# Two-layer transformer trunk with HGRN, RWKV and GLA mixers

A Trainium2 kernel in Tile, and a series of changes to it. Each change is traced through the code, then its result is given.

The kernel carries 536 token columns (16 meta, 512 prompt, 8 sample) through feed-forward blocks, an even mixer that joins HGRN and RWKV scans, and an odd GLA mixer. Each weight block that `unit` takes is loaded into `raw` and split into `whi` and `wlo`; TensorE accumulates three products per step into PSUM banks, and VectorE empties them. The residual `X['x']` is written to DRAM by `leave` before a mixer and read back by `enter`, so that the mixer can use its SBUF space. Python generators such as `waves`, `hgrn_thread` and `rsample` are stepped in turn to interleave independent work in program order. Tile derives all semaphores from the tile accesses in that order, and each tag's `bufs` limits how many of its tiles are live.

## The inputs

The reference program's inputs, by name, type and shape:

~~~text
x_prompt: float32 [1, 512, 1024]
x_sample: float32 [8, 1, 1024]
state_hgrn: float32 [1, 8, 4, 128, 128]
state_rwkv: float32 [1, 8, 8, 64, 64]
state_rwkv_shift: float32 [1, 8, 1792]
state_gla: float32 [1, 8, 4, 128, 256]
meta_tokens: float32 [16, 1024]
norm_ffn1: float32 [2, 1024]
ffn1_gate: float32 [2, 1024, 2816]
ffn1_up: float32 [2, 1024, 2816]
ffn1_down: float32 [2, 2816, 1024]
norm_mix: float32 [2, 1024]
even_w_in: float32 [1, 1024, 3840]
hgrn_lb: float32 [1, 512]
hgrn_norm: float32 [1, 512]
rwkv_mu: float32 [1, 1792]
rwkv_w0: float32 [1, 512]
rwkv_w2: float32 [1, 64, 512]
rwkv_a0: float32 [1, 512]
rwkv_a2: float32 [1, 64, 512]
rwkv_g2: float32 [1, 128, 512]
rwkv_kk: float32 [1, 512]
rwkv_ka: float32 [1, 512]
rwkv_rk: float32 [1, 512]
rwkv_ln_w: float32 [1, 512]
rwkv_ln_b: float32 [1, 512]
even_w_out: float32 [1, 1024, 1024]
odd_w_in: float32 [1, 1024, 3088]
gla_gate_up: float32 [1, 16, 512]
gla_gate_b: float32 [1, 512]
gla_norm: float32 [1, 256]
odd_w_out: float32 [1, 1024, 1024]
norm_ffn2: float32 [2, 1024]
ffn2_gate: float32 [2, 1024, 2816]
ffn2_up: float32 [2, 1024, 2816]
ffn2_down: float32 [2, 2816, 1024]
final_norm: float32 [1024]
~~~

## The kernel

This version passes the check below. Parts that the changes do not touch are left out, as marked.

~~~python
import math
from contextlib import ExitStack, contextmanager
from itertools import chain
import numpy as np
import concourse.bass as bass
import concourse.tile as tile
from concourse import mybir
from concourse._compat import with_exitstack
F32 = mybir.dt.float32
F32R = mybir.dt.float32r
U8 = mybir.dt.uint8
AF = mybir.ActivationFunctionType
ALU = mybir.AluOpType
AX = mybir.AxisListType
T = 536
TP = 528
PARTS = [(0, 272), (272, 536)]
NM = 16
NB = 8
D = 1024
NK = 8
DFF = 2816
FT = 22
EPS = 1e-6
GN_EPS = 64e-5
DECAY_C = math.exp(-0.5)
CHUNKS = [(0, 16)] + [(16 + 64 * j, 64) for j in range(8)]
LEVELS = [1, 2, 4, 8, 16, 32, 64]
VECS = [
# ... lines 30 to 34 left out
VROW = {}
# ... lines 36 to 38 left out
    _r += _c
NVEC = _r
NT = 6
NBD = 4
HRATE = 0.5
OSTEP = 5
ORATE = 0.45
WPRIO = 60
RS = 6
CF_ID, CF_ONE, CF_BONE, CF_MG, CF_II, CF_RM, CF_END = 0, 128, 256, 384, 896, 1152, 1688
CU_R, CU_G, CU_END = 0, 6 * 256, 6 * 256 + 8 * 128
def const_arrays():
    p = np.arange(128)
    h, t = p // 64, p % 64
    same = h[:, None] == h[None, :]
    row, col = t[:, None], t[None, :]
    eye = np.eye(128, dtype=np.float32)
    cf = np.zeros((128, CF_END), np.float32)
    cf[:, CF_ID:CF_ID + 128] = eye
    cf[:, CF_ONE:CF_ONE + 128] = 1.0
    cf[:, CF_BONE:CF_BONE + 128] = same
    up_strict = same & (row < col)
    up_incl = row <= np.arange(64)[None, :]
    cf[:, CF_MG:CF_MG + 512] = np.concatenate(
        [same & (col < row), up_strict, up_incl, up_strict, up_incl], axis=1)
    cf[:, CF_II:CF_II + 256] = np.concatenate([eye, eye], axis=1)
    rm = np.ones((T,), np.float32)
    for c0, _ in CHUNKS:
        rm[c0] = 0.0
    rm[TP:] = 0.0
    cf[:, CF_RM:CF_RM + T] = rm[None, :]
    cu = np.zeros((128, CU_END), np.float32)
    for i, b in enumerate(LEVELS[:6]):
        low = same & (row // (2 * b) == col // (2 * b)) & ((row // b) % 2 == 1) & ((col // b) % 2 == 0)
        cu[:, CU_R + 256 * i:CU_R + 256 * i + 256] = np.concatenate([low, low.T], axis=1)
    s, u = p[:, None], p[None, :]
    cu[:, CU_G:CU_G + 128] = s == u
    for i, b in enumerate(LEVELS):
        m = (s // (2 * b) == u // (2 * b)) & ((u // b) % 2 == 1) & ((s // b) % 2 == 0)
        cu[:, CU_G + 128 * (i + 1):CU_G + 128 * (i + 2)] = m
    return cf, cu
@with_exitstack
def trunk(ctx, tc, A, O):
    nc = tc.nc
    P = 128
    cnt = [0]
    def til(pool, shape, tag, dt=F32, bufs=None):
        cnt[0] += 1
        kw = {} if bufs is None else {"bufs": bufs}
        return pool.tile(shape, dt, tag=tag, name=f"{tag}_{cnt[0]}", **kw)
    cst = ctx.enter_context(tc.tile_pool(name="cst", bufs=1))
    act = ctx.enter_context(tc.tile_pool(name="act", bufs=1))
    wpool = ctx.enter_context(tc.tile_pool(name="wpool", bufs=3))
    dram = ctx.enter_context(tc.tile_pool(name="dram", bufs=2, space=bass.MemoryType.DRAM))
    rings = {}
    @contextmanager
    def psum(**sizes):
        with ExitStack() as es:
            for tag, n in sizes.items():
                rings[tag] = es.enter_context(tc.tile_pool(name=f"ps{tag}", bufs=n, space=bass.MemoryType.PSUM))
            yield
    def bank(tag="m"):
        return til(rings[tag], [P, 512], tag)
# ... lines 102 to 113 left out
    def vec(name, i):
        r = VROW[name] + i
        return vcol[:, r:r + 1]
    def wide(lhsT, rhs, fn, parts=PARTS, tag="m"):
        for a, b in parts:
            ps = bank(tag)
            nc.tensor.matmul(ps[:, :b - a], lhsT, rhs[:, a:b], start=True, stop=True)
            fn(ps[:, :b - a], slice(a, b))
    X = {}
    npool = ctx.enter_context(tc.tile_pool(name="npool", bufs=1))
    def sum_to_rstd(acc, scale, lhs, out):
        def fn(ps, sl):
            nc.scalar.activation(out[:, sl], ps, AF.Sqrt, bias=epst[:, 0:1], scale=scale)
            nc.vector.reciprocal(out[:, sl], out[:, sl])
        wide(lhs, acc, fn)
    def squares(tiles):
        acc = None
        for ap in tiles:
            if acc is None:
                acc = til(npool, [P, T], "acc")
                nc.scalar.activation(acc, ap, AF.Square)
            else:
                sq = til(npool, [P, T], "sq")
                nc.scalar.activation(sq, ap, AF.Square)
                nc.vector.tensor_add(acc, acc, sq)
        return acc
    def norm_split(name, l, sl=slice(0, T)):
        for k in range(NK):
            g = vec(name, 8 * l + k)
            x = X['x'][:, k, sl]
            nc.scalar.activation(hh[:, k, sl], x, AF.Copy, scale=g)
            nc.vector.scalar_tensor_tensor(hl[:, k, sl], x, g, hh[:, k, sl].bitcast(F32), ALU.mult, ALU.subtract)
    def late(make):
        made = []
        def get():
            if not made:
                made.append(make())
            return made[0]
        return get
    def norm_rstd():
        acc = squares([X['x'][:, k] for k in range(NK)])
        def make():
            rstd = til(npool, [P, T], "rstd", bufs=2)
            sum_to_rstd(acc, 1.0 / D, ones, rstd)
            return rstd
        return late(make)
    def norm_in(name, l):
        norm_split(name, l)
        return norm_rstd()
    def unit(w, r0, c0, nk):
        raw = til(wpool, [P, NK, P], "raw", bufs=2)
        hi = til(wpool, [P, NK, P], "whi", F32R, bufs=2)
        lo = til(wpool, [P, NK, P], "wlo", F32R, bufs=2)
        nc.sync.dma_start(raw[:, :nk], w[r0:r0 + nk * P, c0:c0 + P].rearrange("(k p) m -> p k m", p=P))
        with tc.high_priority(WPRIO):
            nc.scalar.copy(hi[:, :nk], raw[:, :nk])
            nc.vector.tensor_sub(lo[:, :nk], raw[:, :nk], hi[:, :nk].bitcast(F32))
        return hi, lo
    def dense(u, nk, rh, rl, fn, parts=PARTS):
        hi, lo = u
        for a, b in parts:
            ps = bank("d")
            o = ps[:, :b - a]
            for k in range(nk):
                h, l = rh(k)[:, a:b], rl(k)[:, a:b]
                nc.tensor.matmul(o, hi[:, k], h, start=(k == 0), stop=False)
                nc.tensor.matmul(o, hi[:, k], l, start=False, stop=False)
                nc.tensor.matmul(o, lo[:, k], h, start=False, stop=(k == nk - 1))
            fn(o, slice(a, b))
    def proj(w, c0, fn, parts=PARTS, u=None):
        dense(u or unit(w, 0, c0, NK), NK, lambda k: hh[:, k], lambda k: hl[:, k], fn, parts)
    def pair(items, rstd):
        us = [u or unit(w, 0, c0, NK) for w, c0, _, u in items]
        outs = []
        for part in PARTS:
            for u, (_, _, fn, _) in zip(us, items):
                dense(u, NK, lambda k: hh[:, k], lambda k: hl[:, k],
                      lambda ps, sl, fn=fn: outs.append((fn, ps, sl)), [part])
                rstd()
        for fn, ps, sl in outs:
            fn(ps, sl)
    def scaled(out, rstd):
        return lambda ps, sl: nc.vector.tensor_mul(out[:, sl], ps, rstd()[:, sl])
    def ffn(l, pre, rstd, first=None, done=None, start=None):
        wg, wu, wd = A[f"{pre}_gate"][l], A[f"{pre}_up"][l], A[f"{pre}_down"][l]
        with tc.tile_pool(name="ffn", bufs=2) as fp:
            for k0, k1 in ((0, 8), (8, 16), (16, 22)):
                hid = []
                for j in range(k0, k1):
                    g = til(fp, [P, T], "g")
                    uu = til(fp, [P, T], "uu")
                    s = til(fp, [P, T], "s")
                    if j == 0:
                        us = first or (None, None)
                        pair([(wg, 0, scaled(g, rstd), us[0]), (wu, 0, scaled(uu, rstd), us[1])], rstd)
                        if start is not None:
                            start()
                        nc.scalar.activation(s, g, AF.Silu)
                    else:
                        proj(wg, 128 * j, scaled(g, rstd))
                        nc.scalar.activation(s, g, AF.Silu)
                        proj(wu, 128 * j, scaled(uu, rstd))
                    nc.vector.tensor_mul(s, s, uu)
                    fh = til(fp, [P, T], "fh", F32R, bufs=12)
                    fl = til(fp, [P, T], "fl", F32R, bufs=12)
                    nc.scalar.copy(fh, s)
                    nc.vector.tensor_sub(fl, s, fh.bitcast(F32))
                    hid.append((fh, fl))
                nk = k1 - k0
                fin = done is not None and k1 == FT
                for parts in ([PARTS[:1], PARTS[1:]] if fin else [PARTS]):
                    for m in range(NK):
                        def add(ps, sl, xv=X['x'][:, m]):
                            nc.vector.scalar_tensor_tensor(xv[:, sl], ps, 0.5, xv[:, sl], ALU.mult, ALU.add)
                        dense(unit(wd, 128 * k0, 128 * m, nk), nk, lambda k: hid[k][0], lambda k: hid[k][1], add,
                              parts)
                        if fin:
                            done(m, parts[0])
    def mix_out(w, part):
        for m in range(NK):
            xv = X['x'][:, m]
            proj(w, 128 * m, lambda ps, sl: nc.vector.tensor_add(xv[:, sl], ps, xv[:, sl]), [part])
            yield
    def gla_core(hp, q, k, f, vs, emit_o, s_out, hb):
        nv = len(vs)
        W = 128 * nv
        acc = til(hp, [P, 4, P], "acc", bufs=hb)
        accm = til(hp, [NM, NM], "accm", bufs=hb)
        dt_ = til(hp, [P, T], "dlev", bufs=hb)
        def scores(level):
            g = bank().rearrange("p (c t) -> p c t", c=4)
            for c in range(4):
                c0 = NM + 128 * c
                nc.tensor.matmul(g[:, c], k[:, c0:c0 + P], q[:, c0:c0 + P], start=True, stop=True)
            mk = cu[:, CU_G + P * level:CU_G + P * level + P]
            if level == 0:
                nc.vector.memset(acc, 0.0)
# ... lines 251 to 257 left out
        scores(0)
        yield
        nc.vector.tensor_mul(q[:, 0:TP], q[:, 0:TP], f[:, 0:TP])
        dcur, off = f[:, 0:TP], 0
        for li, b in enumerate(LEVELS):
            scores(li + 1)
            lo = 0 if b <= 8 else NM
            n = (TP - lo) // (2 * b)
            dv2 = (dcur if b <= 8 else dcur[:, -2 * n:]).rearrange("p (n w) -> p n w", w=2)
# ... lines 267 to 295 left out
        S = [None]
# ... lines 297 to 321 left out
    def gla_step(hp, q, k, f, vs, emit_o, st_in, st_out, hb, nb):
        nv = len(vs)
        W = 128 * nv
# ... lines 325 to 333 left out
        for b0 in range(0, NB, nb):
# ... lines 335 to 344 left out
            for b in range(nb):
                for i in range(nv):
                    c = NB * i + b0 + b
                    nc.tensor.matmul(po[:, c:c + 1], st[:, b, 128 * i:128 * i + 128],
                                     q[:, TP + b0 + b:TP + b0 + b + 1], start=True, stop=True)
            yield
        for i in range(nv):
            emit_o(i, po[:, NB * i:NB * i + NB], slice(TP, T))
    def even_mixer(rstd, xd, left):
        w_in = A["even_w_in"][0]
        c0 = 2048
        right = ExitStack()
        mx = right.enter_context(tc.tile_pool(name="mx", bufs=1, side="right"))
        g2 = til(mx, [P, 512], "g2")
        lg = til(mx, [P, T], "lg")
        shl = til(mx, [P, 14, 9], "shl")
        R = [dict(sl=til(mx, [P, 4, T], f"sl{p}"), r=til(mx, [P, T], f"r{p}"), wc=til(mx, [P, 9], f"wc{p}"),
                  ws=til(mx, [P, NB], f"ws{p}"))
             for p in range(4)]
        oa = [til(mx, [P, T], f"oa{h}") for h in range(4)]
        nc.scalar.dma_start(g2, A["rwkv_g2"][0])
        he = ExitStack()
        hp = he.enter_context(tc.tile_pool(name="hp", bufs=1))
        th = hgrn_thread(hp, rstd, w_in, oa)
        with psum(d=4, m=4):
            with tc.tile_pool(name="etmp", bufs=1, side="right") as tmp:
                rwkv_in(tmp, rstd, w_in, c0, g2, lg, shl, R, th)
        with psum(d=2, m=2, w=4):
            pb = right.enter_context(tc.tile_pool(name="pb", bufs=1, side="right"))
            ts = chain(*(rsample(R[p], p, lambda i: til(npool, [P, T], ("acc", "sq")[i])) for p in range(4)))
            tw = waves(pb, R)
            state = {"h": True}
            late = None
            credit = 0.0
            def late_steps():
                hgrn_norm(oa)
                yield
                for p in range(4):
                    yield from rpost(pb, p, R[p], g2, lg, 0)
            xp = None
            n = 0
            for w in tw:
                n += 1
                if n % RS == 0:
                    next(ts, None)
                if state["h"]:
                    credit += HRATE
                    while credit >= 1.0 and state["h"]:
                        credit -= 1.0
                        if next(th, None) is None:
                            state["h"] = False
                            he.close()
                            xp = left.enter_context(tc.tile_pool(name="xp1", bufs=1))
                            enter(xp, xd)
                elif w >= 6:
                    if late is None:
                        late = late_steps()
                    next(late, None)
            if state["h"]:
                for _ in th:
                    pass
                he.close()
                xp = left.enter_context(tc.tile_pool(name="xp1", bufs=1))
                enter(xp, xd)
            for _ in ts:
                pass
            if late is None:
                late = late_steps()
            for _ in late:
                pass
            for p in (0, 2):
                gens = [rpost(pb, i, R[i], g2, lg, 1) for i in (p, p + 1)]
                while gens:
                    gens = [g for g in gens if next(g, 0) is None]
            for part in PARTS:
                for _ in mix_out(A["even_w_out"][0], part):
                    pass
                norm_split("norm_ffn2", 0, slice(*part))
        right.close()
    def hgrn_norm(oa):
        acc = squares(oa)
        ro = til(npool, [P, T], "rstd", bufs=2)
        sum_to_rstd(acc, 1.0 / 512, ones, ro)
        for k in range(4):
            nc.vector.tensor_mul(oa[k], oa[k], ro)
            gcol = vec("hgrn_norm", k)
            nc.scalar.activation(hh[:, k], oa[k], AF.Copy, scale=gcol)
            nc.vector.scalar_tensor_tensor(hl[:, k], oa[k], gcol, hh[:, k].bitcast(F32), ALU.mult, ALU.subtract)
    def hgrn_thread(hp, rstd, w_in, oa):
        lb = til(hp, [P, 4], "lb")
        oml = til(hp, [P, 4], "oml")
        l4 = vcol[:, VROW["hgrn_lb"]:VROW["hgrn_lb"] + 4]
        pe = til(hp, [P, 4], "pe")
        nc.vector.tensor_sub(pe, l4, l4)
        nc.scalar.activation(pe, pe, AF.Exp)
        rs = til(hp, [P, 4], "rs")
        nc.vector.reciprocal(rs, pe)
        nc.vector.tensor_mul(pe, pe, rs)
        nc.vector.tensor_sub(lb, pe, pe)
        nc.vector.tensor_scalar(oml, lb, -1.0, 1.0, ALU.mult, ALU.add)
        for h in range(4):
            q = til(hp, [P, T], "hq")
            proj(w_in, 128 * h, lambda ps, sl: nc.vector.scalar_tensor_tensor(
                q[:, sl], ps, 128.0 ** -0.5, rstd()[:, sl], ALU.mult, ALU.mult))
# ... lines 449 to 467 left out
            def emit_o(i, ps, sl):
                nc.vector.tensor_mul(oa[h][:, sl], ps, oa[h][:, sl])
# ... lines 470 to 474 left out
    def rwkv_in(tmp, rstd, w_in, c0, g2, lg, shl, R, th):
        def tt():
            return til(tmp, [P, T], "t", bufs=NT)
# ... lines 478 to 481 left out
        def shift_in():
            pb = til(tmp, [P, T + 1], "pb", bufs=2)
            nc.gpsimd.memset(pb[:, 0:1], 0.0)
            return pb
        def shifted(m, out, pb=None):
            if pb is None:
                pb = shift_in()
                proj(w_in, c0 + 128 * m, scaled(pb[:, 1:T + 1], rstd))
            nc.scalar.copy(shl[:, m], pb[:, TP:T + 1])
            df = tt()
            nc.gpsimd.tensor_sub(df[:, 0:TP], pb[:, 0:TP], pb[:, 1:TP + 1])
            nc.gpsimd.tensor_sub(df[:, TP:T], shp[:, m], pb[:, TP + 1:T + 1])
            nc.vector.scalar_tensor_tensor(out, df, vec("rwkv_mu", m), pb[:, 1:T + 1], ALU.mult, ALU.add)
        def rows_in(p):
            Q = R[p]
            shifted(p, Q["r"])
            shifted(4 + p, Q["sl"][:, 1])
            shifted(8 + p, Q["sl"][:, 2])
        def prep(p):
            Q = R[p]
# ... lines 502 to 585 left out
        def vec3(i):
            return buf(i)[:, :512].rearrange("p (b j) -> p b j", b=NB)
        def bc(i):
            t = vec3(1)
            for h in range(2):
                src = dr[h, i].rearrange("b j -> (b j)").partition_broadcast(64)
                nc.sync.dma_start(t[64 * h:64 * h + 64].rearrange("p b j -> p (b j)"), src)
            return t
# ... lines 594 to 615 left out
    def waves(pool, R):
# ... lines 617 to 622 left out
        S = [None, None]
        sfin = []
        def stage_g(d, ci, U):
# ... lines 626 to 630 left out
            for i in range(2):
                Q = R[2 * d + i]
# ... lines 633 to 651 left out
        def lmask(li):
            return cu[:, CU_R + 256 * li:CU_R + 256 * li + 256].unsqueeze(1).to_broadcast([P, 2, 256])
        def lev_t(U):
            pt = bank("w")
            U["t1"] = til(pool, [P, 2, P], "t1", bufs=2)
            for i in range(2):
                nc.tensor.matmul(pt[:, 128 * i:128 * i + 128], U["gm"][:, i, 128:256], U["xx"][:, i, 0:128],
                                 start=True, stop=True)
            nc.scalar.copy(U["t1"], pt[:, 0:256].rearrange("p (u c) -> p u c", u=2))
        def lev_d(U, li, last):
            pd = bank("w").rearrange("p (u c) -> p u c", u=2)
            xx, t1 = U["xx"], U["t1"]
            for i in range(2):
                if not last:
                    nc.tensor.matmul(pd[:, i, 0:128], xx[:, i, 128:256], t1[:, i], start=True, stop=True)
                nc.tensor.matmul(pd[:, i, 128:256], t1[:, i], xx[:, i, 128:256], start=True, stop=True)
            sl = slice(128, 256) if last else slice(0, 256)
            nc.vector.copy_predicated(xx[:, :, sl], lmask(li)[:, :, sl], pd[:, :, sl])
        def st_p(d, ci, U):
            pp = bank("w")
            first = S[d] is None
            for i in range(2):
                o = pp[:, 128 * i:128 * i + 128]
                nc.tensor.matmul(o, U["gm"][:, i, 320:448], U["tm"][:, i, 256:384], start=True, stop=first)
                if not first:
                    nc.tensor.matmul(o, U["bd"][i][:, 384:512], S[d][:, i], start=False, stop=True)
            U["pp"] = til(pool, [P, 2, P], "pp", bufs=2)
            nc.scalar.copy(U["pp"], pp[:, 0:256].rearrange("p (u c) -> p u c", u=2))
        def st_sa(d, ci, U):
            ps = bank("w")
            for i in range(2):
                nc.tensor.matmul(ps[:, 128 * i:128 * i + 128], U["xx"][:, i, 128:256], U["pp"][:, i],
                                 start=True, stop=True)
            U["sa"] = til(pool, [P, 2, P], "sa", bufs=2)
            nc.scalar.copy(U["sa"], ps[:, 0:256].rearrange("p (u c) -> p u c", u=2))
# ... lines 687 to 702 left out
        def st_y(d, ci, U):
# ... lines 704 to 706 left out
            for i in range(2):
                Q = R[2 * d + i]
# ... lines 709 to 716 left out
        for w in range(10):
            A_, B_ = [], []
            cur = None
            if w < 9:
                cur = [dict(), dict()]
                nl = 6 if CHUNKS[w][1] == 64 else 4
                for d in range(2):
                    A_.append(lambda d=d: stage_g(d, w, cur[d]))
                for li in range(1, nl):
                    for d in range(2):
                        A_.append(lambda d=d: lev_t(cur[d]))
                    for d in range(2):
                        A_.append(lambda d=d, li=li: lev_d(cur[d], li, li == nl - 1))
            if prev is not None:
                for fn in (st_p, st_sa, st_s, st_y):
                    for d in range(2):
                        B_.append(lambda d=d, fn=fn: fn(d, w - 1, prev[d]))
            if B_ and A_:
                order = [B_[0], B_[1], A_[0], B_[2], B_[3], B_[4], B_[5], B_[6], A_[1], B_[7]] + A_[2:]
            else:
                order = B_ + A_
            for fn in order:
                fn()
                yield w
            prev = cur
        for d in range(2):
            for i in range(2):
                p = 2 * d + i
                ps = bank("w")
                nc.tensor.transpose(ps[:, :P], S[d][:, i], ident)
                so = til(pool, [P, 64], "so", bufs=2)
                for h in range(2):
                    nc.scalar.copy(so[64 * h:64 * h + 64], ps[64 * h:64 * h + 64, 64 * h:64 * h + 64])
                nc.sync.dma_start(O["rwkv_prompt"][0, 0, 2 * p:2 * p + 2].rearrange("h i j -> (h i) j"), so)
    def rpost(pool, p, Q, g2, lg, part):
        a, b = PARTS[part]
        n = b - a
        r, k, v, y = (z[:, a:b] for z in (Q["r"], Q["sl"][:, 1], Q["sl"][:, 2], Q["sl"][:, 3]))
        def tt():
            return til(pool, [P, 272], "t", bufs=4)[:, :n]
        def over(lhsT, rhs, fn):
            wide(lhsT, rhs, lambda ps, sl: fn(ps), [(0, n)], "w")
        yc = tt()
        over(bones, y, lambda ps: nc.vector.scalar_tensor_tensor(yc, ps, -1.0 / 64, y, ALU.mult, ALU.add))
        yield
        sq = tt()
        nc.scalar.activation(sq, yc, AF.Square)
        over(bones, sq, lambda ps: nc.scalar.activation(y, ps, AF.Sqrt, bias=epst[:, 1:2], scale=1.0 / 64))
        yield
        nc.vector.reciprocal(y, y)
        nc.vector.scalar_tensor_tensor(r, r, vec("rwkv_rk", p), k, ALU.mult, ALU.mult)
        over(bones, r, lambda ps: nc.vector.tensor_mul(sq, ps, v))
        nc.vector.tensor_mul(yc, yc, y)
        yield
        nc.vector.tensor_scalar(yc, yc, vec("rwkv_ln_w", p), vec("rwkv_ln_b", p), ALU.mult, ALU.add)
        nc.vector.tensor_add(yc, yc, sq)
        over(g2[:, 128 * p:128 * p + 128], lg[:, a:b], lambda ps: nc.vector.tensor_mul(yc, ps, yc))
        nc.scalar.copy(hh[:, 4 + p, a:b], yc)
        nc.vector.tensor_sub(hl[:, 4 + p, a:b], yc, hh[:, 4 + p, a:b].bitcast(F32))
    def odd_mixer(rstd, xd, left):
        w_in = A["odd_w_in"][0]
        with ExitStack() as es:
            mx = es.enter_context(tc.tile_pool(name="gx", bufs=1, side="right"))
            hp = es.enter_context(tc.tile_pool(name="gp", bufs=1, side="right"))
            es.enter_context(psum(d=3, m=5))
            oall = til(mx, [P, NK, T], "goall")
            gup = til(mx, [16, 512], "gup")
            nc.scalar.dma_start(gup, A["gla_gate_up"][0])
            gd = til(mx, [P, T], "gd")
            def gproj(h):
                q = til(mx, [P, T], "hq", bufs=4)
                def qscaled(ps, sl):
                    nc.vector.scalar_tensor_tensor(q[:, sl], ps, 128.0 ** -0.5, rstd()[:, sl], ALU.mult, ALU.mult)
                if h == 0:
                    pair([(w_in, 2048, scaled(gd, rstd), None), (w_in, 0, qscaled, None)], rstd)
                else:
                    proj(w_in, 128 * h, qscaled)
                yield 1
                f = til(mx, [P, T], "hf", bufs=4)
                e = til(mx, [P, T], "og", bufs=2)
                gb = vec("gla_gate_b", h)
                def gate(ps, sl):
                    nc.scalar.activation(e[:, sl], ps, AF.Abs, bias=gb)
                    nc.vector.tensor_scalar(f[:, sl], ps, gb, 0.0, ALU.add, ALU.min)
                wide(gup[:, 128 * h:128 * h + 128], gd[0:16], gate)
                nc.scalar.activation(e, e, AF.Exp, scale=-1.0)
                nc.scalar.activation(e, e, AF.Ln, bias=1.0)
                nc.vector.tensor_sub(f, f, e)
                nc.scalar.activation(f, f, AF.Exp, scale=1.0 / 16.0)
                k = til(mx, [P, T], "hk", bufs=4)
                proj(w_in, 512 + 128 * h, scaled(k, rstd))
                yield 1
                vs = []
                for i in range(2):
                    v = til(mx, [P, T], f"hv{i}", bufs=4)
                    proj(w_in, 1024 + 256 * h + 128 * i, scaled(v, rstd))
                    vs.append(v)
                    yield 1
                H[h] = q, k, f, vs
            def gcore(h):
                q, k, f, vs = H[h]
                def emit_o(i, ps, sl):
                    nc.scalar.copy(oall[:, 2 * h + i, sl], ps)
                return (gla_step(hp, q, k, f, vs, emit_o, A["state_gla"][0, :, h], O["gla_sample"][0, :, h], 2, 2),
                        gla_core(hp, q, k, f, vs, emit_o, O["gla_prompt"][0, 0, h], 2))
            sog = {}
            def gates(hs):
                for h in hs:
                    for i in range(2):
                        og = til(mx, [P, T], "og", bufs=2)
                        proj(w_in, 2064 + 256 * h + 128 * i, scaled(og, rstd))
                        s = til(mx, [P, T], "sog", bufs=8)
                        nc.scalar.activation(s, og, AF.Silu)
                        sog[2 * h + i] = s
                        yield 1
            def gpost(h, part):
                sl = slice(*part)
                n = part[1] - part[0]
                sq = [til(mx, [P, 272], "gsq", bufs=4)[:, :n] for _ in range(2)]
                for i in range(2):
                    nc.scalar.activation(sq[i], oall[:, 2 * h + i, sl], AF.Square)
# ... lines 838 to 842 left out
                for i in range(2):
# ... lines 844 to 846 left out
                    nc.vector.scalar_tensor_tensor(o, o, vec("gla_norm", i), sog[k][:, sl], ALU.mult, ALU.mult)
            def split(h, part):
                sl = slice(*part)
                for k in (2 * h, 2 * h + 1):
                    nc.scalar.copy(hh[:, k, sl], oall[:, k, sl])
                    nc.vector.tensor_sub(hl[:, k, sl], oall[:, k, sl], hh[:, k, sl].bitcast(F32))
            def drain(*gens):
                gens = list(gens)
                while gens:
                    gens = [g for g in gens if next(g, "end") != "end"]
            H = {}
            drain(gproj(0))
            fill = chain(gproj(1), gproj(2), gproj(3), gates([0, 1, 2, 3]))
            live = {}
            credit = 0.0
            done = 0
            t = 0
            while done < 4:
                if t % OSTEP == 0 and t // OSTEP < 4:
                    h = t // OSTEP
                    while h not in H:
                        next(fill)
                    live[h] = list(gcore(h))
                for h in list(live):
                    live[h] = [g for g in live[h] if next(g, "end") != "end"]
                    if not live[h]:
                        del live[h]
                        done += 1
                        if done == 4:
                            for _ in fill:
                                pass
                        while 2 * h + 1 not in sog:
                            next(fill)
                        for part in PARTS:
                            gpost(h, part)
                            if done == 4:
                                for g in range(4):
                                    split(g, part)
                credit += ORATE
                while credit >= 1.0:
                    credit -= 1.0
                    next(fill, None)
                t += 1
        xp = left.enter_context(tc.tile_pool(name="xp2", bufs=1))
        enter(xp, xd)
        with psum(d=4, m=4):
            for part in PARTS:
                for _ in mix_out(A["odd_w_out"][0], part):
                    pass
                norm_split("norm_ffn2", 1, slice(*part))
    def leave(left):
        xd = til(dram, [P, NK, T], "xd", bufs=2)
        nc.sync.dma_start(xd, X['x'])
        left.close()
        return xd
    def enter(xp, xd):
        X['x'] = til(xp, [P, NK, T], "xT")
        nc.sync.dma_start(X['x'], xd)
    def load(ld):
        nc.sync.dma_start(cf[:, 0:256], A["cf"][:, 0:256])
        vrow = til(ld, [P, P], "vrow")
        vin = til(ld, [16, P], "vin")
        nc.scalar.dma_start(vin, A["norm_ffn1"].rearrange("l (r c) -> (l r) c", c=P))
        us = []
        xrows = []
        for j in range(5):
            n = 128 if j < 4 else 24
            xr = til(ld, [P, D], "xr", bufs=5)
            if j == 0:
                nc.sync.dma_start(xr[0:16], A["meta_tokens"])
                nc.sync.dma_start(xr[16:128], A["x_prompt"][0, 0:112])
            elif j < 4:
                nc.sync.dma_start(xr, A["x_prompt"][0, 128 * j - 16:128 * j + 112])
            else:
                nc.sync.dma_start(xr[0:16], A["x_prompt"][0, 496:512])
                nc.sync.dma_start(xr[16:24], A["x_sample"].rearrange("b o d -> (b o) d"))
            xrows.append((xr, n))
            if j == 2:
                us.append(unit(A["ffn1_gate"][0], 0, 0, NK))
        us.append(unit(A["ffn1_up"][0], 0, 0, NK))
        nc.vector.memset(epst[:, 0:1], EPS)
        nc.vector.memset(epst[:, 1:2], GN_EPS)
        ss = til(ld, [P, 5], "ss")
        nc.vector.memset(ss, 1.0)
        def columns(rows, r0, n):
            pv = bank()
            nc.tensor.transpose(pv[:, :n], rows[0:n], ident[0:n, 0:n])
            nc.scalar.copy(vcol[:, r0:r0 + n], pv[:, :n])
        columns(vin, 0, 16)
        for j, (xr, n) in enumerate(xrows):
            for g in range(2):
# ... lines 938 to 943 left out
                if g == 0:
                    nc.scalar.copy(dst, ptv[:, :, :n])
                else:
                    nc.vector.tensor_copy(dst, ptv[:, :, :n])
            if j == 2:
                norm_split("norm_ffn1", 0, slice(*PARTS[0]))
        norm_split("norm_ffn1", 0, slice(*PARTS[1]))
        for j, (xr, n) in enumerate(xrows):
            sq = til(ld, [P, D], "sqr", bufs=2)
            nc.scalar.activation(sq[0:n], xr[0:n], AF.Square, accum_out=ss[0:n, j:j + 1])
        def make():
            nc.scalar.activation(ss, ss, AF.Sqrt, bias=epst[:, 0:1], scale=1.0 / D)
            nc.vector.reciprocal(ss, ss)
            rstd = til(npool, [P, T], "rstd", bufs=2)
            for j, (xr, n) in enumerate(xrows):
                rb = til(ld, [P, P], "rb", bufs=2)
                nc.vector.tensor_copy(rb[0:n], ss[0:n, j:j + 1].to_broadcast([n, P]))
                pr = bank()
                nc.tensor.matmul(pr[:, :n], rb[0:n], ident[0:n, 0:n], start=True, stop=True)
                nc.scalar.copy(rstd[:, 128 * j:128 * j + n], pr[:, :n])
            return rstd
        def rest():
            nc.scalar.dma_start(cf[:, 256:CF_END], A["cf"][:, 256:CF_END])
            for name, rows in VECS[1:]:
                r = VROW[name] - 16
                src = A[name]
                if len(src.shape) == 1:
                    v2 = src.rearrange("(r c) -> r c", c=P)
                else:
                    v2 = src.rearrange("l (r c) -> (l r) c", c=P)
                nc.sync.dma_start(vrow[r:r + rows], v2)
            columns(vrow, 16, NVEC - 16)
            cus = til(ld, [P, CU_END], "cus")
            nc.scalar.dma_start(cus, A["cu"])
            nc.vector.tensor_copy(cu, cus)
        return us, late(make), rest
    left = ExitStack()
    xp = left.enter_context(tc.tile_pool(name="xp0", bufs=1))
    X['x'] = til(xp, [P, NK, T], "xT")
    with psum(d=4, m=4):
        with tc.tile_pool(name="ld", bufs=1, side="right") as ld:
            first, rstd, rest = load(ld)
            ffn(0, "ffn1", rstd, first, start=rest)
        rstd = norm_in("norm_mix", 0)
        xd = leave(left)
    even_mixer(rstd, xd, left)
    with psum(d=4, m=4):
        ffn(0, "ffn2", norm_rstd())
        ffn(1, "ffn1", norm_in("norm_ffn1", 1))
        rstd = norm_in("norm_mix", 1)
        xd = leave(left)
    odd_mixer(rstd, xd, left)
    with psum(d=4, m=4):
        with tc.tile_pool(name="fin", bufs=1, side="right") as fin:
            gb = til(fin, [P, D], "gb")
            nc.scalar.dma_start(gb, A["final_norm"].partition_broadcast(P))
            yt = til(fin, [P, 4, D], "yt")
            ys = til(fin, [NB, D], "ys")
            sp = til(fin, [P, 4, NK], "sp")
            ssp = til(fin, [NB, NK], "ssp")
            def rows(k, part):
                js = (0, 1) if part == PARTS[0] else (2, 3)
                jl = slice(js[0], js[1] + 1)
                ck = slice(128 * k, 128 * k + 128)
# ... lines 1008 to 1031 left out
            def scale_out(js):
                tot = til(fin, [P, 2], "tot", bufs=2)
                nc.vector.tensor_reduce(tot, sp[:, js[0]:js[1] + 1], AX.X, ALU.add)
                nc.scalar.activation(tot, tot, AF.Sqrt, bias=epst[:, 0:1], scale=1.0 / D)
                nc.vector.reciprocal(tot, tot)
                nc.vector.tensor_scalar_mul(yt[:, js[0]], yt[:, js[0]], tot[:, 0:1])
                nc.scalar.activation(yt[:, js[1]], yt[:, js[1]], AF.Copy, scale=tot[:, 1:2])
                for j in js:
                    nc.sync.dma_start(O["y_prompt"][0, 128 * j:128 * j + 128], yt[:, j])
            ffn(1, "ffn2", norm_rstd(), done=rows)
    left.close()
_INS = ["x_prompt", "x_sample", "state_hgrn", "state_rwkv", "state_rwkv_shift", "state_gla", "meta_tokens",
# ... lines 1044 to 1047 left out
_OUTS = [("y_prompt", (1, 512, 1024)), ("y_sample", (8, 1, 1024)), ("hgrn_prompt", (1, 1, 4, 128, 128)),
# ... lines 1049 to 1051 left out
def kernel(**inputs):
# ... lines 1053 to 1060 left out
    for name in _INS + ["cf", "cu"]:
        a = cf if name == "cf" else cu if name == "cu" else _np.ascontiguousarray(inputs[name])
        arrays[f"in_{name}_dram"] = a
        ins[name] = nc.dram_tensor(f"in_{name}_dram", a.shape, _mybir.dt.from_np(a.dtype), kind="ExternalInput").ap()
    for i, (name, shape) in enumerate(_OUTS):
        outs[name] = nc.dram_tensor(f"out_{i}_dram", shape, _mybir.dt.float32, kind="ExternalOutput").ap()
# ... lines 1067 to 1071 left out
~~~

## The check

Each version is built for the chip and then run in the instruction-level simulator with its race detector on. The run must end, and the outputs must be finite and agree with the reference within bounds. A version can fail by a data race (a PSUM bank conflict among them), a semaphore race, a deadlock, NaN or inf, wrong values, a read of memory that it has not written, or a refusal by the build. The simulator fills memory that was never written with NaN and refuses most reads of bytes that still belong to an earlier tile. Tile gives a tile its slot at its first write; tiles of one tag take their slots in the order in which the code first writes them, while other ready work may be reordered; a deadlock over slots is found when the kernel is built.

## Change 1, to the kernel above

~~~diff
--- before.py
+++ after.py
@@ -206,8 +206,6 @@
                     if j == 0:
                         us = first or (None, None)
                         pair([(wg, 0, scaled(g, rstd), us[0]), (wu, 0, scaled(uu, rstd), us[1])], rstd)
-                        if start is not None:
-                            start()
                         nc.scalar.activation(s, g, AF.Silu)
                     else:
                         proj(wg, 128 * j, scaled(g, rstd))
@@ -219,6 +217,8 @@
                     nc.scalar.copy(fh, s)
                     nc.vector.tensor_sub(fl, s, fh.bitcast(F32))
                     hid.append((fh, fl))
+                    if j == 1 and start is not None:
+                        start()
                 nk = k1 - k0
                 fin = done is not None and k1 == FT
                 for parts in ([PARTS[:1], PARTS[1:]] if fin else [PARTS]):
@@ -777,14 +777,16 @@
         w_in = A["odd_w_in"][0]
         with ExitStack() as es:
             mx = es.enter_context(tc.tile_pool(name="gx", bufs=1, side="right"))
-            hp = es.enter_context(tc.tile_pool(name="gp", bufs=1, side="right"))
             es.enter_context(psum(d=3, m=5))
+            inner = ExitStack()
+            qp = inner.enter_context(tc.tile_pool(name="gq", bufs=1, side="right"))
+            hp = inner.enter_context(tc.tile_pool(name="gp", bufs=1, side="right"))
             oall = til(mx, [P, NK, T], "goall")
             gup = til(mx, [16, 512], "gup")
             nc.scalar.dma_start(gup, A["gla_gate_up"][0])
             gd = til(mx, [P, T], "gd")
             def gproj(h):
-                q = til(mx, [P, T], "hq", bufs=4)
+                q = til(qp, [P, T], "hq", bufs=4)
                 def qscaled(ps, sl):
                     nc.vector.scalar_tensor_tensor(q[:, sl], ps, 128.0 ** -0.5, rstd()[:, sl], ALU.mult, ALU.mult)
                 if h == 0:
@@ -792,7 +794,7 @@
                 else:
                     proj(w_in, 128 * h, qscaled)
                 yield 1
-                f = til(mx, [P, T], "hf", bufs=4)
+                f = til(qp, [P, T], "hf", bufs=4)
                 e = til(mx, [P, T], "og", bufs=2)
                 gb = vec("gla_gate_b", h)
                 def gate(ps, sl):
@@ -803,12 +805,12 @@
                 nc.scalar.activation(e, e, AF.Ln, bias=1.0)
                 nc.vector.tensor_sub(f, f, e)
                 nc.scalar.activation(f, f, AF.Exp, scale=1.0 / 16.0)
-                k = til(mx, [P, T], "hk", bufs=4)
+                k = til(qp, [P, T], "hk", bufs=4)
                 proj(w_in, 512 + 128 * h, scaled(k, rstd))
                 yield 1
                 vs = []
                 for i in range(2):
-                    v = til(mx, [P, T], f"hv{i}", bufs=4)
+                    v = til(qp, [P, T], f"hv{i}", bufs=4)
                     proj(w_in, 1024 + 256 * h + 128 * i, scaled(v, rstd))
                     vs.append(v)
                     yield 1
@@ -873,6 +875,9 @@
                         del live[h]
                         done += 1
                         if done == 4:
+                            inner.close()
+                            xp = left.enter_context(tc.tile_pool(name="xp2", bufs=1))
+                            enter(xp, xd)
                             for _ in fill:
                                 pass
                         while 2 * h + 1 not in sog:
@@ -887,8 +892,6 @@
                     credit -= 1.0
                     next(fill, None)
                 t += 1
-        xp = left.enter_context(tc.tile_pool(name="xp2", bufs=1))
-        enter(xp, xd)
         with psum(d=4, m=4):
             for part in PARTS:
                 for _ in mix_out(A["odd_w_out"][0], part):
@@ -922,8 +925,7 @@
                 nc.sync.dma_start(xr[16:24], A["x_sample"].rearrange("b o d -> (b o) d"))
             xrows.append((xr, n))
             if j == 2:
-                us.append(unit(A["ffn1_gate"][0], 0, 0, NK))
-        us.append(unit(A["ffn1_up"][0], 0, 0, NK))
+                us += [unit(A[f"ffn1_{w}"][0], 0, 0, NK) for w in ("gate", "up")]
         nc.vector.memset(epst[:, 0:1], EPS)
         nc.vector.memset(epst[:, 1:2], GN_EPS)
         ss = til(ld, [P, 5], "ss")
@@ -963,7 +965,7 @@
                 nc.scalar.copy(rstd[:, 128 * j:128 * j + n], pr[:, :n])
             return rstd
         def rest():
-            nc.scalar.dma_start(cf[:, 256:CF_END], A["cf"][:, 256:CF_END])
+            nc.sync.dma_start(cf[:, 256:CF_END], A["cf"][:, 256:CF_END])
             for name, rows in VECS[1:]:
                 r = VROW[name] - 16
                 src = A[name]
@@ -974,7 +976,7 @@
                 nc.sync.dma_start(vrow[r:r + rows], v2)
             columns(vrow, 16, NVEC - 16)
             cus = til(ld, [P, CU_END], "cus")
-            nc.scalar.dma_start(cus, A["cu"])
+            nc.sync.dma_start(cus, A["cu"])
             nc.vector.tensor_copy(cu, cus)
         return us, late(make), rest
     left = ExitStack()
~~~

The change runs `rest()` after the second feed-forward tile, takes head inputs and scan temporaries in `odd_mixer` from pools closed after the fourth head, reloads `X['x']` there, and reorders some loads. Two things are to be checked: whether no tile of `gq` or `gp` is accessed in the code after `inner.close()`, and whether nothing ahead of the moved `start()` reads what `rest()` loads.

`H` holds `q, k, f, vs` from `gq`, and only `gcore` takes them out of it; `gp` reaches only the generators that `gcore` returns. `done` is 4 when `gla_step` and `gla_core` of every head have returned, so their accesses stand before `inner.close()`. `H[3]` is set in the `next(fill)` call that enters `gates`, so no `gproj` step is left in `fill`. `gates` takes `og` and `sog` from `mx`, `gpost` takes `gsq` from `mx`, and `split` reads `oall`. `gp` and `gq` are the innermost pools on the right. The 20 slots of `gq` give back 42,880 bytes a partition, `xT` needs 17,152, and `xd` was filled by `leave`. The first place holds.

`rest()` fills `cf` from column 256, `vcol` from column 16, and `cu`. Tiles j = 0 and 1 read weights, `hh`, `hl` and `rstd`; its `make` reads `ss`, `epst` and `ident`, inside `cf[:, 0:256]`. `norm_split` read `norm_ffn1`, loaded through `vin`. `norm_mix` is first read after `ffn`, `ld` is still open, and j == 1 comes once. The second place holds.

Verdict: it passes the check.

Result: the version passed the check.

## Change 2, to the kernel above

~~~diff
--- before.py
+++ after.py
@@ -887,8 +887,6 @@
                     credit -= 1.0
                     next(fill, None)
                 t += 1
-        xp = left.enter_context(tc.tile_pool(name="xp2", bufs=1))
-        enter(xp, xd)
         with psum(d=4, m=4):
             for part in PARTS:
                 for _ in mix_out(A["odd_w_out"][0], part):
@@ -922,8 +920,7 @@
                 nc.sync.dma_start(xr[16:24], A["x_sample"].rearrange("b o d -> (b o) d"))
             xrows.append((xr, n))
             if j == 2:
-                us.append(unit(A["ffn1_gate"][0], 0, 0, NK))
-        us.append(unit(A["ffn1_up"][0], 0, 0, NK))
+                us += [unit(A[f"ffn1_{w}"][0], 0, 0, NK) for w in ("gate", "up")]
         nc.vector.memset(epst[:, 0:1], EPS)
         nc.vector.memset(epst[:, 1:2], GN_EPS)
         ss = til(ld, [P, 5], "ss")
~~~

The change deletes the opening of `xp2` and the `enter(xp, xd)` call at the end of `odd_mixer`, and issues the first up-projection weight load beside the gate load. Two things are to be checked: whether `X['x']` names a live tile holding the residual when `mix_out` adds into it, and whether two slots each of `raw`, `whi` and `wlo` serve both early `unit` calls.

After the start only `enter` rebinds `X['x']`, and its last call before `odd_mixer` is in `even_mixer`, giving `xT` of `xp1`. `leave(left)` copies that tile to `xd` and closes `xp1`. `mix_out` still adds into `X['x'][:, m]`, so Tile cannot release the tile's 17,152 bytes a partition before those adds.

`gx` and `gp` open after the close, with these bytes counted as free, and every `d` bank of `gproj` and `gates` is emptied into a `gx` tile. A `gp` tile laid on these bytes waits for the release. The evacuations behind it stop, the three `d` slots stay held, and the next matmul waits. Both `whi` slots stay held by weights still to be used, so the next conversion waits; both `raw` slots stay full, so the next load waits. `hh` is never filled for `mix_out`, whose adds must come before the release. The circle is closed.

The two early `unit` calls take two of two slots in each tag; the third call comes at j = 1, after `pair`. That place holds.

Verdict: it deadlocks.

Result: the version deadlocked.

~~~text
DeadlockException: Deadlock detected!
Tile whi_2862_20340 (needed by I-20343, InstTensorCopy from kernel.py::169) is waiting for a slot of tag 'whi' of pool 'wpool' (bufs=2); all of that tag's slots are held by whi_2800_20018, whi_2829_20188.
Tile d_2803_20049 (needed by I-20050, InstMatmult from kernel.py::179) is waiting for a slot of tag 'd' of pool 'psd' (bufs=3); all of that tag's slots are held by d_2795_19962, d_2796_19988, d_2802_20023.
Tile raw_2919_20674 (needed by I-20677, InstDMACopy from kernel.py::167) is waiting for a slot of tag 'raw' of pool 'wpool' (bufs=2); all of that tag's slots are held by raw_2861_20339, raw_2886_20506.
If the tiles on a line above must be live at the same time, raise bufs= for their tag or give some of them another tag.
  line 1064, in kernel: with _tile.TileContext(nc) as tc:
~~~

## Change 3, on top of change 1

~~~diff
--- before.py
+++ after.py
@@ -45,6 +45,7 @@
 ORATE = 0.45
 WPRIO = 60
 RS = 6
+LATE = [(0, 272), (272, 464), (464, 536)]
 CF_ID, CF_ONE, CF_BONE, CF_MG, CF_II, CF_RM, CF_END = 0, 128, 256, 384, 896, 1152, 1688
 CU_R, CU_G, CU_END = 0, 6 * 256, 6 * 256 + 8 * 128
 def const_arrays():
@@ -160,14 +161,16 @@
     def norm_in(name, l):
         norm_split(name, l)
         return norm_rstd()
-    def unit(w, r0, c0, nk):
+    def unit(w, r0, c0, nk, cuts=1):
         raw = til(wpool, [P, NK, P], "raw", bufs=2)
         hi = til(wpool, [P, NK, P], "whi", F32R, bufs=2)
         lo = til(wpool, [P, NK, P], "wlo", F32R, bufs=2)
         nc.sync.dma_start(raw[:, :nk], w[r0:r0 + nk * P, c0:c0 + P].rearrange("(k p) m -> p k m", p=P))
         with tc.high_priority(WPRIO):
-            nc.scalar.copy(hi[:, :nk], raw[:, :nk])
-            nc.vector.tensor_sub(lo[:, :nk], raw[:, :nk], hi[:, :nk].bitcast(F32))
+            for i in range(cuts):
+                ks = slice(nk * i // cuts, nk * (i + 1) // cuts)
+                nc.scalar.copy(hi[:, ks], raw[:, ks])
+                nc.vector.tensor_sub(lo[:, ks], raw[:, ks], hi[:, ks].bitcast(F32))
         return hi, lo
     def dense(u, nk, rh, rl, fn, parts=PARTS):
         hi, lo = u
@@ -225,14 +228,15 @@
                     for m in range(NK):
                         def add(ps, sl, xv=X['x'][:, m]):
                             nc.vector.scalar_tensor_tensor(xv[:, sl], ps, 0.5, xv[:, sl], ALU.mult, ALU.add)
-                        dense(unit(wd, 128 * k0, 128 * m, nk), nk, lambda k: hid[k][0], lambda k: hid[k][1], add,
+                        dense(unit(wd, 128 * k0, 128 * m, nk, 2 if fin else 1), nk, lambda k: hid[k][0], lambda k: hid[k][1], add,
                               parts)
                         if fin:
                             done(m, parts[0])
     def mix_out(w, part):
         for m in range(NK):
             xv = X['x'][:, m]
-            proj(w, 128 * m, lambda ps, sl: nc.vector.tensor_add(xv[:, sl], ps, xv[:, sl]), [part])
+            proj(w, 128 * m, lambda ps, sl: nc.vector.tensor_add(xv[:, sl], ps, xv[:, sl]), [part],
+                 unit(w, 0, 128 * m, NK, 2))
             yield
     def gla_core(hp, q, k, f, vs, emit_o, s_out, hb):
         nv = len(vs)
@@ -379,8 +383,12 @@
             def late_steps():
                 hgrn_norm(oa)
                 yield
-                for p in range(4):
-                    yield from rpost(pb, p, R[p], g2, lg, 0)
+                for span in LATE:
+                    for p in (0, 2):
+                        gens = [rpost(mx, i, R[i], g2, lg, *span) for i in (p, p + 1)]
+                        while gens:
+                            gens = [g for g in gens if next(g, 0) is None]
+                            yield
             xp = None
             n = 0
             for w in tw:
@@ -406,16 +414,10 @@
                 he.close()
                 xp = left.enter_context(tc.tile_pool(name="xp1", bufs=1))
                 enter(xp, xd)
-            for _ in ts:
-                pass
             if late is None:
                 late = late_steps()
-            for _ in late:
+            for _ in chain(ts, late):
                 pass
-            for p in (0, 2):
-                gens = [rpost(pb, i, R[i], g2, lg, 1) for i in (p, p + 1)]
-                while gens:
-                    gens = [g for g in gens if next(g, 0) is None]
             for part in PARTS:
                 for _ in mix_out(A["even_w_out"][0], part):
                     pass
@@ -748,8 +750,7 @@
                 for h in range(2):
                     nc.scalar.copy(so[64 * h:64 * h + 64], ps[64 * h:64 * h + 64, 64 * h:64 * h + 64])
                 nc.sync.dma_start(O["rwkv_prompt"][0, 0, 2 * p:2 * p + 2].rearrange("h i j -> (h i) j"), so)
-    def rpost(pool, p, Q, g2, lg, part):
-        a, b = PARTS[part]
+    def rpost(pool, p, Q, g2, lg, a, b):
         n = b - a
         r, k, v, y = (z[:, a:b] for z in (Q["r"], Q["sl"][:, 1], Q["sl"][:, 2], Q["sl"][:, 3]))
         def tt():
~~~

The change runs `rpost` over three `LATE` spans inside `late_steps`, two entries of `R` at a time with temporaries from `mx`, and splits some weight conversions in two. Two things are to be checked: whether `st_y` and `rsample` have written every column of a span before `rpost` reads it, and whether four `t` slots in `mx` suffice for two interleaved `rpost` generators.

Wave `w` emits `st_y` for chunk `w - 1`, and `late_steps` gets one call per yield from wave 6 on, once `th` is spent. Call 1 is `hgrn_norm`. A pair of `rpost` generators takes 4 calls, so span (0, 272) takes calls 2 to 9, (272, 464) calls 10 to 17 and (464, 536) calls 18 to 25. Wave 6 has 8 + 22 = 30 yields, and nothing ties a span to a wave.

In wave 6 `st_y` reaches chunk 5, columns 272 to 335. `rpost` goes on to column 535 and writes in place: `y`, plane 3 of `sl`, becomes a reciprocal root of up to about 39.5, and `r` becomes r·rk·k. Besides its pool `waves` gets only `R`, whose `T`-wide tiles are `sl` and `r`. Chunks 7 and 8 are staged in waves 7 and 8, from overwritten columns, and the products in the `w` banks overflow. A second risk: nothing in `late_steps` puts columns 528 to 535 behind `ts`.

Each `rpost` holds `yc` and `sq`; two generators fill the four `t` slots, and the next pair waits only for finished work. That place holds.

Verdict: it produces NaN or inf.

Result: the version produced NaN or inf.

~~~text
NonfiniteError: w_1502_9366 has 4 nonfinite elements, 0.01220703125%
~~~

## Change 4, on top of change 1

~~~diff
--- before.py
+++ after.py
@@ -45,6 +45,7 @@
 ORATE = 0.45
 WPRIO = 60
 RS = 6
+LATE = [0, 272, 400, 536]
 CF_ID, CF_ONE, CF_BONE, CF_MG, CF_II, CF_RM, CF_END = 0, 128, 256, 384, 896, 1152, 1688
 CU_R, CU_G, CU_END = 0, 6 * 256, 6 * 256 + 8 * 128
 def const_arrays():
@@ -160,14 +161,16 @@
     def norm_in(name, l):
         norm_split(name, l)
         return norm_rstd()
-    def unit(w, r0, c0, nk):
+    def unit(w, r0, c0, nk, cuts=1):
         raw = til(wpool, [P, NK, P], "raw", bufs=2)
         hi = til(wpool, [P, NK, P], "whi", F32R, bufs=2)
         lo = til(wpool, [P, NK, P], "wlo", F32R, bufs=2)
         nc.sync.dma_start(raw[:, :nk], w[r0:r0 + nk * P, c0:c0 + P].rearrange("(k p) m -> p k m", p=P))
         with tc.high_priority(WPRIO):
-            nc.scalar.copy(hi[:, :nk], raw[:, :nk])
-            nc.vector.tensor_sub(lo[:, :nk], raw[:, :nk], hi[:, :nk].bitcast(F32))
+            for i in range(cuts):
+                ks = slice(nk * i // cuts, nk * (i + 1) // cuts)
+                nc.scalar.copy(hi[:, ks], raw[:, ks])
+                nc.vector.tensor_sub(lo[:, ks], raw[:, ks], hi[:, ks].bitcast(F32))
         return hi, lo
     def dense(u, nk, rh, rl, fn, parts=PARTS):
         hi, lo = u
@@ -225,14 +228,15 @@
                     for m in range(NK):
                         def add(ps, sl, xv=X['x'][:, m]):
                             nc.vector.scalar_tensor_tensor(xv[:, sl], ps, 0.5, xv[:, sl], ALU.mult, ALU.add)
-                        dense(unit(wd, 128 * k0, 128 * m, nk), nk, lambda k: hid[k][0], lambda k: hid[k][1], add,
+                        dense(unit(wd, 128 * k0, 128 * m, nk, 2 if fin else 1), nk, lambda k: hid[k][0], lambda k: hid[k][1], add,
                               parts)
                         if fin:
                             done(m, parts[0])
     def mix_out(w, part):
         for m in range(NK):
             xv = X['x'][:, m]
-            proj(w, 128 * m, lambda ps, sl: nc.vector.tensor_add(xv[:, sl], ps, xv[:, sl]), [part])
+            proj(w, 128 * m, lambda ps, sl: nc.vector.tensor_add(xv[:, sl], ps, xv[:, sl]), [part],
+                 unit(w, 0, 128 * m, NK, 2))
             yield
     def gla_core(hp, q, k, f, vs, emit_o, s_out, hb):
         nv = len(vs)
@@ -375,12 +379,19 @@
             tw = waves(pb, R)
             state = {"h": True}
             late = None
+            at = [0]
             credit = 0.0
             def late_steps():
                 hgrn_norm(oa)
                 yield
-                for p in range(4):
-                    yield from rpost(pb, p, R[p], g2, lg, 0)
+                for span in zip(LATE, LATE[1:]):
+                    while at[0] < 10 and CHUNKS[at[0] - 1][0] < span[1]:
+                        yield
+                    for p in (0, 2):
+                        gens = [rpost(mx, i, R[i], g2, lg, *span) for i in (p, p + 1)]
+                        while gens:
+                            gens = [g for g in gens if next(g, 0) is None]
+                            yield
             xp = None
             n = 0
             for w in tw:
@@ -396,7 +407,8 @@
                             he.close()
                             xp = left.enter_context(tc.tile_pool(name="xp1", bufs=1))
                             enter(xp, xd)
-                elif w >= 6:
+                else:
+                    at[0] = w
                     if late is None:
                         late = late_steps()
                     next(late, None)
@@ -406,16 +418,11 @@
                 he.close()
                 xp = left.enter_context(tc.tile_pool(name="xp1", bufs=1))
                 enter(xp, xd)
-            for _ in ts:
-                pass
             if late is None:
                 late = late_steps()
-            for _ in late:
+            at[0] = 10
+            for _ in chain(ts, late):
                 pass
-            for p in (0, 2):
-                gens = [rpost(pb, i, R[i], g2, lg, 1) for i in (p, p + 1)]
-                while gens:
-                    gens = [g for g in gens if next(g, 0) is None]
             for part in PARTS:
                 for _ in mix_out(A["even_w_out"][0], part):
                     pass
@@ -748,8 +755,7 @@
                 for h in range(2):
                     nc.scalar.copy(so[64 * h:64 * h + 64], ps[64 * h:64 * h + 64, 64 * h:64 * h + 64])
                 nc.sync.dma_start(O["rwkv_prompt"][0, 0, 2 * p:2 * p + 2].rearrange("h i j -> (h i) j"), so)
-    def rpost(pool, p, Q, g2, lg, part):
-        a, b = PARTS[part]
+    def rpost(pool, p, Q, g2, lg, a, b):
         n = b - a
         r, k, v, y = (z[:, a:b] for z in (Q["r"], Q["sl"][:, 1], Q["sl"][:, 2], Q["sl"][:, 3]))
         def tt():
~~~

The change starts `late_steps` once `hgrn_thread` ends, holds each `LATE` span behind a test on `at[0]`, takes `rpost` temporaries from `mx`, and halves some weight conversions. Two things are to be checked: whether `hgrn_norm` and an unfinished `rsample` can share the single `acc` and `sq` slots of `npool`, and whether the `at[0]` test admits only spans whose columns `st_y` has written.

The lambda given to `rsample` makes `buf(0)` an `acc` tile and `buf(1)` an `sq` tile of `npool`, one slot each; `bc` takes a fresh `sq` through `vec3(1)`. `ts` moves one step in six yields. `late_steps` now starts when `th` ends, in any wave, and nothing puts `ts` ahead of `hgrn_norm`.

A paused `rsample` holds the `acc` slot. `squares(oa)` asks for `acc` and waits. Its first `sq` needs only `oa[1]`, so it takes the `sq` slot, but its reader `nc.vector.tensor_add(acc, acc, sq)` waits for the new `acc`. The next `sq` of `squares` waits too, and the `sq` tiles that `rsample` still needs stand behind it. So `rsample` cannot finish and give up `acc`: the circle is closed. `hh` stays unfilled, `mix_out` leaves two `whi` and two `raw` slots held, and the third `whi` and the fifth `raw` wait.

For `w` from 1 to 9 the test asks that chunk `w - 1` start at or beyond the span's end: wave 6 for 272, wave 8 for 400, and `at[0] = 10` for 536. Every chunk below was written in earlier waves, so that place holds from wave 1 on.

Verdict: it deadlocks.

Result: the version deadlocked.

~~~text
DeadlockException: Deadlock detected!
Tile acc_1256_8407 (needed by I-8408, InstActivation from kernel.py::135) is waiting for a slot of tag 'acc' of pool 'npool' (bufs=1); all of that tag's slots are held by acc_1179_8084.
Tile whi_1615_9831 (needed by I-9834, InstTensorCopy from kernel.py::172) is waiting for a slot of tag 'whi' of pool 'wpool' (bufs=2); all of that tag's slots are held by whi_1607_9763, whi_1611_9797.
Tile raw_1622_9898 (needed by I-9901, InstDMACopy from kernel.py::168) is waiting for a slot of tag 'raw' of pool 'wpool' (bufs=2); all of that tag's slots are held by raw_1614_9830, raw_1618_9864.
Tile sq_1258_8412 (needed by I-8413, InstActivation from kernel.py::138) is waiting for a slot of tag 'sq' of pool 'npool' (bufs=1); all of that tag's slots are held by sq_1257_8409.
[cut]
~~~

## Change 5, on top of change 1

~~~diff
--- before.py
+++ after.py
@@ -45,6 +45,7 @@
 ORATE = 0.45
 WPRIO = 60
 RS = 6
+LATE = [0, 272, 400, 536]
 CF_ID, CF_ONE, CF_BONE, CF_MG, CF_II, CF_RM, CF_END = 0, 128, 256, 384, 896, 1152, 1688
 CU_R, CU_G, CU_END = 0, 6 * 256, 6 * 256 + 8 * 128
 def const_arrays():
@@ -160,14 +161,16 @@
     def norm_in(name, l):
         norm_split(name, l)
         return norm_rstd()
-    def unit(w, r0, c0, nk):
+    def unit(w, r0, c0, nk, cuts=1):
         raw = til(wpool, [P, NK, P], "raw", bufs=2)
         hi = til(wpool, [P, NK, P], "whi", F32R, bufs=2)
         lo = til(wpool, [P, NK, P], "wlo", F32R, bufs=2)
         nc.sync.dma_start(raw[:, :nk], w[r0:r0 + nk * P, c0:c0 + P].rearrange("(k p) m -> p k m", p=P))
         with tc.high_priority(WPRIO):
-            nc.scalar.copy(hi[:, :nk], raw[:, :nk])
-            nc.vector.tensor_sub(lo[:, :nk], raw[:, :nk], hi[:, :nk].bitcast(F32))
+            for i in range(cuts):
+                ks = slice(nk * i // cuts, nk * (i + 1) // cuts)
+                nc.scalar.copy(hi[:, ks], raw[:, ks])
+                nc.vector.tensor_sub(lo[:, ks], raw[:, ks], hi[:, ks].bitcast(F32))
         return hi, lo
     def dense(u, nk, rh, rl, fn, parts=PARTS):
         hi, lo = u
@@ -225,14 +228,15 @@
                     for m in range(NK):
                         def add(ps, sl, xv=X['x'][:, m]):
                             nc.vector.scalar_tensor_tensor(xv[:, sl], ps, 0.5, xv[:, sl], ALU.mult, ALU.add)
-                        dense(unit(wd, 128 * k0, 128 * m, nk), nk, lambda k: hid[k][0], lambda k: hid[k][1], add,
+                        dense(unit(wd, 128 * k0, 128 * m, nk, 2 if fin else 1), nk, lambda k: hid[k][0], lambda k: hid[k][1], add,
                               parts)
                         if fin:
                             done(m, parts[0])
     def mix_out(w, part):
         for m in range(NK):
             xv = X['x'][:, m]
-            proj(w, 128 * m, lambda ps, sl: nc.vector.tensor_add(xv[:, sl], ps, xv[:, sl]), [part])
+            proj(w, 128 * m, lambda ps, sl: nc.vector.tensor_add(xv[:, sl], ps, xv[:, sl]), [part],
+                 unit(w, 0, 128 * m, NK, 2))
             yield
     def gla_core(hp, q, k, f, vs, emit_o, s_out, hb):
         nv = len(vs)
@@ -375,12 +379,20 @@
             tw = waves(pb, R)
             state = {"h": True}
             late = None
+            at = [0]
             credit = 0.0
             def late_steps():
+                yield from ts
                 hgrn_norm(oa)
                 yield
-                for p in range(4):
-                    yield from rpost(pb, p, R[p], g2, lg, 0)
+                for span in zip(LATE, LATE[1:]):
+                    while at[0] < 10 and CHUNKS[at[0] - 1][0] < span[1]:
+                        yield
+                    for p in (0, 2):
+                        gens = [rpost(mx, i, R[i], g2, lg, *span) for i in (p, p + 1)]
+                        while gens:
+                            gens = [g for g in gens if next(g, 0) is None]
+                            yield
             xp = None
             n = 0
             for w in tw:
@@ -406,16 +418,11 @@
                 he.close()
                 xp = left.enter_context(tc.tile_pool(name="xp1", bufs=1))
                 enter(xp, xd)
-            for _ in ts:
-                pass
             if late is None:
                 late = late_steps()
+            at[0] = 10
             for _ in late:
                 pass
-            for p in (0, 2):
-                gens = [rpost(pb, i, R[i], g2, lg, 1) for i in (p, p + 1)]
-                while gens:
-                    gens = [g for g in gens if next(g, 0) is None]
             for part in PARTS:
                 for _ in mix_out(A["even_w_out"][0], part):
                     pass
@@ -748,8 +755,7 @@
                 for h in range(2):
                     nc.scalar.copy(so[64 * h:64 * h + 64], ps[64 * h:64 * h + 64, 64 * h:64 * h + 64])
                 nc.sync.dma_start(O["rwkv_prompt"][0, 0, 2 * p:2 * p + 2].rearrange("h i j -> (h i) j"), so)
-    def rpost(pool, p, Q, g2, lg, part):
-        a, b = PARTS[part]
+    def rpost(pool, p, Q, g2, lg, a, b):
         n = b - a
         r, k, v, y = (z[:, a:b] for z in (Q["r"], Q["sl"][:, 1], Q["sl"][:, 2], Q["sl"][:, 3]))
         def tt():
~~~

The change makes `late_steps` finish `ts` before `hgrn_norm`, then runs `rpost` over `LATE` spans behind a test on `at[0]`, with temporaries from `mx` and some weight conversions halved. Two things are to be checked: whether the values `at[0]` takes hold each span until `st_y` has written its columns, and whether `rsample` is done with `acc` and `sq` before `hgrn_norm` takes them.

`at[0]` starts at 0, and the only other assignment is `at[0] = 10`, after the loop over `tw`; the branch `elif w >= 6:` does not touch it. During the waves the test therefore reads `CHUNKS[-1][0]`, which is 464. It asks 464 < 272 and 464 < 400, both false, so the first two spans pass at once; only (400, 536) is held.

At wave 6 `st_y` reaches chunk 5, columns 272 to 335. Chunk 6, columns 336 to 399, is written in steps 8 and 10 of wave 7. Wave 6 alone gives 30 calls; behind the rest of `ts`, `hgrn_norm` takes 1 and span (0, 272) takes 8. Span (272, 400) then normalises plane 3 of `sl` before chunk 6's `y` is there, and fills `hh` and `hl` from it. `st_y` writes chunk 6's columns afterwards, and no line reads them again. Prompt rows 320 to 383 go wrong.

`yield from ts` returns only when all four `rsample` generators have ended, so their `acc` and `sq` accesses precede those of `hgrn_norm`. That place holds.

Verdict: it gives wrong values.

Result: the version gave wrong values.

~~~text
output 0 (1, 512, 1024): relative error 4.979e-01 (under 2e-2 is asked for); farthest at (0, 363, 628): 26.599346160888672 for -16.609413146972656
output 1 (8, 1, 1024): relative error 4.848e-06 (under 2e-2 is asked for); farthest at (6, 0, 739): 6.956430435180664 for 6.956255912780762
output 2 (1, 1, 4, 128, 128): relative error 2.348e-06 (under 2e-2 is asked for); farthest at (0, 0, 2, 26, 11): 0.9195586442947388 for 0.9195522665977478
output 3 (1, 1, 8, 64, 64): relative error 7.545e-06 (under 2e-2 is asked for); farthest at (0, 0, 2, 2, 36): -10.126558303833008 for -10.126659393310547
output 4 (1, 1, 1792): relative error 1.690e-06 (under 2e-2 is asked for); farthest at (0, 0, 1433): 1.1201807260513306 for 1.1201872825622559
[cut]
~~~
